# A change to a kernel

A Trainium2 kernel in Tile. Each change is traced through the code before it is run; then its result is given, and at the end why.

## The inputs

From the reference program:

~~~python
D_MODEL = 1024
BATCH = 1
SEQ = 256
DEPTH = 2
GRID_W = 64
CTX_LEN = 256
EPS = 1e-6
NEG_INF = -1e30
W_A = 256
W_B = 256
W_C = 256
W_D = 256
D_MIX = W_A + W_B + W_C + W_D
N_GROUPS = 4
GROUP_W = D_MIX // N_GROUPS
CONV_A = 3
CONV_B = 31
CHUNK = 128
H_C = 4
DH_C = W_C // H_C
H_D = 4
DH_D = W_D // H_D
WIN_R = 8
WIN_C = 16
OFF_A = 0
OFF_B = OFF_A + 3 * W_A
OFF_C = OFF_B + 2 * W_B
OFF_D = OFF_C + 2 * W_C
OFF_KV = OFF_D + W_D
IN_COLS = OFF_D + 3 * W_D
D_FF = 2816
N_EXPERTS = 8
TOP_K = 2
D_FF_EXPERT = 3584
MOE_BLOCK = 128
N_DENSE = (DEPTH + 1) // 2
N_MOE = DEPTH // 2
kernel_name = "hybrid_headgroup_dit_moe"
_drawn_inputs = setup_inputs
def setup_inputs(seed: int = 0) -> dict:
    key = jax.random.key(seed)
    ks = jax.random.split(key, 32)
    L = DEPTH
    def nrm(k, shape, scale):
        return jax.random.normal(k, shape, jnp.float32) * scale
    return {
        "x": nrm(ks[0], (BATCH, SEQ, D_MODEL), 1.0),
        "c": nrm(ks[1], (BATCH, D_MODEL), 1.0),
        "ctx": nrm(ks[2], (BATCH, CTX_LEN, D_MODEL), 1.0),
        "c_ctx": nrm(ks[3], (D_MODEL,), 1.0),
        "w_mod": nrm(ks[4], (L, D_MODEL, 6 * D_MODEL), 0.5 * D_MODEL ** -0.5),
        "b_mod": nrm(ks[5], (L, 6 * D_MODEL), 0.01),
        "norm1_g": 1.0 + nrm(ks[6], (L, D_MODEL), 0.1),
        "norm2_g": 1.0 + nrm(ks[7], (L, D_MODEL), 0.1),
        "w_in": nrm(ks[8], (L, D_MODEL, IN_COLS), D_MODEL ** -0.5),
        "conv_a_w": nrm(ks[9], (L, CONV_A, W_A), CONV_A ** -0.5),
        "conv_b_w": nrm(ks[10], (L, CONV_B, W_B), CONV_B ** -0.5),
        "conv_b_b": nrm(ks[11], (L, W_B), 0.02),
        "conv_ln_g": 1.0 + nrm(ks[12], (L, W_B), 0.1),
        "conv_ln_b": nrm(ks[13], (L, W_B), 0.1),
        "sgu_ln_g": 1.0 + nrm(ks[14], (L, W_C), 0.1),
        "sgu_ln_b": nrm(ks[15], (L, W_C), 0.1),
        "sgu_w": nrm(ks[16], (L, H_C, CHUNK, CHUNK), CHUNK ** -0.5),
        "sgu_b": 1.0 + nrm(ks[17], (L, H_C, CHUNK), 0.1),
        "rpb": nrm(ks[18], (L, H_D, 2 * WIN_R - 1, 2 * WIN_C - 1), 0.1),
        "group_g": 1.0 + nrm(ks[19], (L, D_MIX), 0.1),
        "w_out": nrm(ks[20], (L, D_MIX, D_MODEL), D_MIX ** -0.5),
        "ffn_w1": nrm(ks[21], (N_DENSE, D_MODEL, D_FF), D_MODEL ** -0.5),
        "ffn_w3": nrm(ks[22], (N_DENSE, D_MODEL, D_FF), D_MODEL ** -0.5),
        "ffn_w2": nrm(ks[23], (N_DENSE, D_FF, D_MODEL), D_FF ** -0.5),
        "router_w": nrm(ks[24], (N_MOE, D_MODEL, N_EXPERTS), D_MODEL ** -0.5),
        "router_b": nrm(ks[25], (N_MOE, N_EXPERTS), 0.01),
        "moe_w1": nrm(ks[26], (N_MOE, N_EXPERTS, D_MODEL, D_FF_EXPERT), D_MODEL ** -0.5),
        "moe_w3": nrm(ks[27], (N_MOE, N_EXPERTS, D_MODEL, D_FF_EXPERT), D_MODEL ** -0.5),
        "moe_w2": nrm(ks[28], (N_MOE, N_EXPERTS, D_FF_EXPERT, D_MODEL), D_FF_EXPERT ** -0.5),
        "final_g": 1.0 + nrm(ks[29], (D_MODEL,), 0.1),
    }
def setup_inputs(seed=0):
    import zlib
    import numpy as np
    out = dict(_drawn_inputs(seed))
    spreads = {}
    factors = {'conv_b_b': 5.878,
     'sgu_ln_g': 3.414,
     'sgu_ln_b': 3.205,
     'sgu_b': 3.734,
     'rpb': 8.0,
     'router_b': 6.232}
    for name, (base, spread) in spreads.items():
        noise = np.random.default_rng([zlib.crc32(name.encode()), seed]).standard_normal(out[name].shape)
        drawn = base * np.exp(spread * noise) if base else spread * noise
        out[name] = __import__('jax').numpy.asarray(drawn.astype(out[name].dtype))
    for name, factor in factors.items():
        out[name] = (out[name] * factor).astype(out[name].dtype)
    return out
~~~

## The kernel

This version passes the check below. Parts that the changes do not touch are left out, as marked.

~~~python
from contextlib import ExitStack
import concourse.bass as bass
import concourse.tile as tile
from concourse import mybir
from concourse.bass import ds
from concourse._compat import with_exitstack
F32 = mybir.dt.float32
F32R = mybir.dt.float32r
I32 = mybir.dt.int32
AF = mybir.ActivationFunctionType
OP = mybir.AluOpType
AX = mybir.AxisListType
P = 128
D = 1024
KD = 8
NFF = 22
NE = 8
NSL = 7
# ... lines 19 to 28 left out
def tile_hybrid_headgroup_dit_moe(ctx: ExitStack, tc: tile.TileContext, a, out: bass.AP):
    nc = tc.nc
    cp = ctx.enter_context(tc.tile_pool(name="cp", bufs=1))
    pp = ctx.enter_context(tc.tile_pool(name="pp", bufs=1, space=bass.MemoryType.PSUM))
# ... lines 33 to 39 stand in the diff
    oT = oM2 + M2N
    oR = oT + NTMP * 512
    def fa(o, *shape):
# ... lines 43 to 49 left out
            v = v.rearrange("p (a b c) -> p a b c", a=shape[0], b=shape[1])
        return v
    def ra(o, *shape):
# ... lines 53 to 59 stand in the diff
    xs = fa(0, 4, D)
    G = [fa(4096 + i * D, D) for i in range(4)]
    tmp_n = [0]
    def tmp(*shape):
        i = tmp_n[0] % NTMP
        tmp_n[0] += 1
        return fa(oT + i * 512, *shape)
# ... lines 67 to 76 stand in the diff
    chunks = []
    raw_of = {}
    raw_j = []
    def w_dma(n=None):
        while free_slots and st["dma"] < (len(plan) if n is None else n):
            j = st["dma"]
            o = free_slots.pop(0)
            raw_of[j] = o
            src = plan[j][1]
            nc.sync.dma_start(o, src() if callable(src) else src)
# ... lines 87 to 96 stand in the diff
            free_slots.remove(o)
    def w_split(n):
        while st["split"] < min(n, len(chunks) if LIM[0] is None else LIM[0]):
            i = st["split"]
            j, c = chunks[i]
            while raw_j and raw_j[0] < j and len(plan[raw_j[0]]) == 3:
                r = raw_j.pop(0)
                plan[r][2](raw_of[r].rearrange("p (a b) -> p a b", a=2))
                release(r)
            if j >= st["dma"]:
                w_dma()
            if j >= st["dma"]:
# ... lines 109 to 130 stand in the diff
    GRP = {"bg": 0, "cg": 1, "xa": 2, "ba": 3, "bgate": 4, "cu": 5, "cv": 6, "q": 7, "k": 8, "v": 9}
    def p_win(l, g):
        plan.append((("win", l, g), a["w_in"][l, GRP[g]]))
    def p_mod(l, n):
        for r in range(2):
            plan.append((("mod", l, n), a["w_mod"][l, n, r]))
    def p_modr(l, b):
        plan.append((("modr", l, b), a["w_modt"][l, b], lambda raw: mod_rows(l, b, raw)))
    def p_wout(l, order):
        for j in order:
            plan.append((("wout", l, j), a["w_out"][l, j]))
    ident = cp.tile([P, P], F32, name="ident")
    tri = cp.tile([P, P], F32, name="tri")
    ones = cp.tile([P, P], F32, name="ones")
    iota = cp.tile([P, 256], F32, name="iota")
    sel_ = cp.tile([P, 256], F32, name="sel")
    pv = cp.tile([P, 2, NPV], F32, name="pv")
    lc = cp.tile([P, 1280], F32, name="lc")
    cc = cp.tile([P, 8, 2], F32, name="cc")
    cs32 = cp.tile([P, 8, 32], F32, name="cs32")
    rw = cp.tile([P, 8, NE], F32, name="rw")
    rb = cp.tile([P, NE], F32, name="rb")
    modT = [cp.tile([P, 48, 2], F32, name=f"modT{l}") for l in range(2)]
    small = cp.tile([P, 272], F32, name="small")
    ti = cp.tile([P, 16], I32, name="ti")
# ... lines 156 to 168 left out
    def load_lc(l, eng):
        eng.dma_start(sgu_g, a["sgu_ln_g"][l:l + 1].to_broadcast([P, 256]))
        eng.dma_start(sgu_b, a["sgu_ln_b"][l:l + 1].to_broadcast([P, 256]))
        for h in range(4):
            eng.dma_start(sgu_bias[(h % 2) * 64:(h % 2) * 64 + 64, h // 2, :],
                                a["sgu_b"][l, h:h + 1].to_broadcast([64, P]))
        eng.dma_start(sgu_w, a["sgu_w"][l])
    bgs = []
    def pump(n=1):
        for _ in range(n):
            for g in list(bgs):
# ... lines 180 to 183 left out
    def drain(g):
        for _ in g:
# ... lines 186 to 205 left out
        for _ in range(n):
            nc.tensor.matmul(b[:, 0:P], ones, ones, start=True, stop=True)
    def mod_slice(l, n, want, each=None):
        kind, half = divmod(n, 2)
        ps = bank("acc" if n < 4 else "mm")
        for r in range(2):
# ... lines 212 to 215 left out
            raw = raw_of[j].rearrange("p (a b) -> p a b", a=4)
            for q in range(4):
                nc.tensor.matmul(ps[32 * q:32 * q + 32], cs32[:, 4 * r + q, :], raw[:, q], start=r == 0, stop=r == 1,
                                 skip_group_check=True)
# ... lines 220 to 243 left out
        for hf in range(2):
# ... lines 245 to 265 left out
    def g_row(l, blk, slot, s=LAT, late=False):
        bs = [bank(), bank()]
# ... lines 268 to 270 left out
        for hf in range(2):
# ... lines 272 to 277 left out
    class H:
        def __init__(self, h, l):
            self.h, self.l = h, l
        def cols(self, o, n):
            return H(self.h[:, :, o:o + n], self.l[:, :, o:o + n])
    def row_norm(tbs, xn_o):
        ss = sm(len(tbs))
# ... lines 285 to 293 left out
        for _ in norm_steps(*args):
# ... lines 295 to 310 left out
    def t_block(key, h, n, tag="mm"):
        ps = bank(tag)[:, 0:n]
        wh, wl = w_next(key)
# ... lines 314 to 316 left out
    class T_pair:
# ... lines 318 to 320 left out
        def go(self, b, *ks):
# ... lines 322 to 324 left out
            wh, wl = self.ws[b]
            for k in ks:
                mm3(self.ps[b], wh[:, k * P:k * P + P], wl[:, k * P:k * P + P], h.h[:, k], h.l[:, k], k == 0, k == KD - 1)
    def v_group(key, hs, tag="acc"):
        accs = [bank(tag)[:, 0:256] for _ in hs]
        for c in range(2):
            wh, wl = w_next(key)
# ... lines 332 to 337 left out
    class Mix:
# ... lines 339 to 344 left out
        def part(self, o, n=256):
# ... lines 346 to 348 left out
        def two(self, o, s):
# ... lines 350 to 384 left out
        def conv(self, acc, pad, name, b, nk, bias, k0=0, k1=None):
# ... lines 386 to 395 left out
        def ln_rows(self, src, dst):
            n = len(src)
            mv = sm(2 * n)
            for i in range(n):
                bs = sm(6)
# ... lines 401 to 493 left out
        def gen_d(self, streams, tag="acc"):
            items = [(s, p, qb) for p in range(2) for qb in range(2) for s in range(len(streams))]
# ... lines 496 to 530 left out
            def pv_(it):
# ... lines 532 to 537 left out
                for j in range(n):
                    v = kvs[j // 2][1]
                    for hh in range(2):
                        h = 2 * p_ + hh
                        nc.tensor.matmul(bk[hh * 64:hh * 64 + 64, qb * P:qb * P + P], v[:, j % 2, h * 64:h * 64 + 64],
                                         pts[it, hh][:, j * P:j * P + P], start=j == 0, stop=j == n - 1,
                                         skip_group_check=True)
# ... lines 545 to 574 left out
    def w_out(l, order, yn, mid=None):
        accs = [bank("acc") for _ in range(4)]
        n = 0
        for j in order[:3]:
            for c in range(2):
                k = 2 * j + c
                wh, wl = w_next(("wout", l, j))
# ... lines 582 to 590 left out
    def residual(accs, s, g, sq):
        ss = sm(4)
# ... lines 593 to 613 left out
    def hid(s, f):
# ... lines 615 to 617 left out
    HS = 8192
    def ffn13(h, first):
# ... lines 620 to 625 left out
        for f in range(NFF):
            if f == 0:
                ws = [w_next(("ffn13", f), b) for b in range(2)]
                ps = [bank() for _ in range(2)]
                for q in (LAT, CTX):
# ... lines 631 to 633 left out
                    for (wh, wl), p in zip(ws, ps):
                        for k in range(KD):
                            mm3(p[:, q * 256:q * 256 + 256], wh[:, k * P:k * P + P], wl[:, k * P:k * P + P],
                                hq.h[:, k], hq.l[:, k], k == 0, k == KD - 1)
                fin(*ps, f)
            else:
                p1, p3 = [t_block(("ffn13", f), h, 512) for _ in range(2)]
                fin(p1, p3, f)
    def ffn2(s):
        accs = []
        hs = {}
        def prep(f):
            if f >= NFF:
                return
            o = HS + (f % 3) * 512
            hh, hl = ra(o, 256), ra(o + 256, 256)
            nc.scalar.copy(hh, hid(s, f))
            nc.vector.tensor_sub(hl, hid(s, f), hh)
            hs[f] = (hh, hl)
# ... lines 653 to 655 left out
        accs += [bank("acc") for _ in range(4)]
        for f in range(NFF - 2):
            prep(f + 2)
            wh, wl = w_next(("ffn2", f // 2))
            hh, hl = hs.pop(f)
            for t in range(2):
                for hf in range(2):
                    mm3(accs[2 * t + hf], hh[:, t * P:t * P + P], hl[:, t * P:t * P + P],
                        wh[:, hf * 512:hf * 512 + 512], wl[:, hf * 512:hf * 512 + 512], f == 0, False)
            yield
        last_tile(("ffn2", NFF // 2 - 1), accs, [hs.pop(NFF - 2), hs.pop(NFF - 1)])
# ... lines 667 to 675 left out
    for i, g in enumerate(WIN0):
# ... lines 677 to 680 left out
    for _ in range(2):
# ... lines 682 to 684 left out
    for f in range(NFF):
        plan.append((("ffn13", f), a["ffn13"][f]))
# ... lines 687 to 692 left out
    for ps in range(2):
        for j in range(NFF // 2):
# ... lines 695 to 697 left out
            plan.append((("ffn2", j), a["ffn_w2"][j]))
    for g in ("cg", "xa", "k", "v", "bg"):
        p_win(1, g)
# ... lines 701 to 706 stand in the diff
        if p == 0:
            return a[w][0, i, r]
        o = (i * 2 + r) * P
        return lambda: a[w].rearrange("e i r p c -> e (i r p) c")[ds(expert_of[p](), 1), o:o + P].rearrange("e p c -> p (e c)")
    def p_moe(w, g):
        for r in range(2):
            plan.append(((w, *divmod(g, NSL)), moe_tile(w, *divmod(g, NSL), r)))
    for g in range(LAST + 2):
        if g <= LAST:
            ws = [("moe_w1", g), ("moe_w3", g), ("moe_w2", g - 1)]
            if g in (NSL, (NE - 1) * NSL):
                ws = ws[2:] + ws[:2]
            for w, h in ws:
                if h >= 0:
                    p_moe(w, h)
# ... lines 722 to 735 stand in the diff
    man = ctx.enter_context(ExitStack())
    man.enter_context(tc.manual_schedule())
    nc.sync.dma_start(cc, a["cc"])
    nc.sync.dma_start(xs[:, 2:4], a["x"][:, 2:4])
    nc.sync.dma_start(xs[:, 0:2], a["x"][:, 0:2])
    nc.scalar.dma_start(ident, a["cst"][:, 0:128])
    w_dma()
# ... lines 743 to 746 left out
    nc.scalar.activation(cs32[:, :, 0:2], cc, AF.Silu)
    g0 = [(CTX, 1), (LAT, 0)]
    XT = fa(oM1, 8, 512)
    hT = H(ra(0, 8, 512), ra(4096, 8, 512))
    xn0 = {}
    def flip_x(s, kk):
        b = bank()
        for i in range(2):
            for t in range(2):
                o = i * 256 + t * P
                k = 2 * kk + i
                nc.tensor.transpose(b[:, o:o + P], xn0[s][t][:, k * P:k * P + P], ident)
        nc.scalar.copy(XT[:, 2 * kk:2 * kk + 2, s * 256:s * 256 + 256], b.rearrange("p (a b) -> p a b", a=2))
    def modulate(*ks):
        hs = [tmp(512) for _ in ks]
        for k, h32 in zip(ks, hs):
# ... lines 763 to 770 left out
        for k, h32 in zip(ks, hs):
# ... lines 772 to 782 left out
    w_split(1)
# ... lines 784 to 786 left out
    w_split(2)
# ... lines 788 to 792 left out
    w_split(3)
# ... lines 794 to 796 left out
    w_split(4)
# ... lines 798 to 802 left out
    for i, g in enumerate(WIN0):
        key = ("win", 0, g)
# ... lines 805 to 845 left out
    assert all(o is not csb_slot for o in raw_of.values())
# ... lines 847 to 854 left out
    for _ in steps:
# ... lines 856 to 865 left out
    for f, _ in enumerate(f2):
# ... lines 867 to 871 left out
    h1l = H(ra(0, 8, 256), ra(2048, 8, 256))
    yn_c = H(ra(4096, 8, 256), ra(6144, 8, 256))
# ... lines 874 to 878 left out
    for f in range(EARLY):
        next(f2)
        if f >= EARLY - 2:
            for _ in range(4):
                next(steps, None)
    for _ in steps:
# ... lines 885 to 887 left out
    for g in WIN1:
        key = ("win", 1, g)
        if g == "cv":
            m1.evac_v(g, v_group(key, [h1l.cols(t * P, P) for t in range(2)], "mm"))
            pump()
        else:
            for b in range(2):
                m1.evac(g, b, t_block(key, h1l, 256))
                pump()
        if g == "ba":
            bgs.append(m1.gen_b(3))
        if g == "cu":
            bgs.append(m1.gen_c())
# ... lines 901 to 907 left out
    assert plan[raw_j[0]][0][0] == "moe_w1"
    kept.remove(csb_slot)
    free_slots.append(csb_slot)
    xn = res_norm(accs, CTX, G[3], oM2 + 3584)
    free_slots.append(fa(4096 + 2048, 2048))
    h1c = yn_c
    bias_fin = load_bias(1, oM2, oM2 + 2048, nc.gpsimd)
    free_slots.append(fa(0, 2048))
# ... lines 916 to 919 left out
    free_slots.append(fa(oM2 + 3584, 2048))
    for b in range(2):
        m1.evac("xa", b, t_block(("win", 1, "xa"), h1l, 256, "acc"))
    kc, vc = fa(oM2 + 2560, 2, 256), fa(oM2 + 3072, 2, 256)
    for b in range(2):
        ps = bank()
        wh, wl = w_next(("win", 1, "k"))
        for i, h in enumerate((h1l, h1c)):
            for k in range(KD):
                mm3(ps[:, i * 256:i * 256 + 256], wh[:, k * P:k * P + P], wl[:, k * P:k * P + P], h.h[:, k], h.l[:, k],
                    k == 0, k == KD - 1)
        nc.scalar.copy(m1.kT()[:, b], ps[:, 0:256])
        nc.scalar.copy(kc[:, b], ps[:, 256:512])
    accs = v_group(("win", 1, "v"), [h1l.cols(t * P, P) for t in range(2)] + [h1c.cols(t * P, P) for t in range(2)])
# ... lines 934 to 939 stand in the diff
        nc.tensor.matmul(b[:, 0:NE], modT[1][:, 24 + k, 1:2].to_broadcast([P, P]), rw[:, k, :], start=k == 0, stop=k == 7)
    nc.vector.tensor_add(rb, rb, b[:, 0:NE])
    nc.vector.tensor_tensor(rw, rw, modT[1][:, 32:40, 1:2].to_broadcast([P, 8, NE]), op=OP.mult)
    before = lc[:, 1024:1024 + NE * NE].rearrange("p (a b) -> p a b", a=NE)
    for e in range(NE):
        nc.vector.tensor_scalar(before[:, e], iota[:, 0:NE], float(e), None, op0=OP.is_lt)
    gd = m1.gen_d([(0, [(kc, vc), (m1.kT(), m1.v())], bias)], "mm")
    next(gd)
    yn1 = H(ra(0, 8, 256), ra(2048, 8, 256))
# ... lines 949 to 958 left out
    def mid(n):
        for _ in range((2, 2, 2, 1, 1, 0)[n - 1]):
# ... lines 961 to 963 left out
        if n == 3:
            m1.split_y(0, yn1)
            for o in (oM1 + 2048, oM1 + 4096, oM1 + 6144):
                free_slots.append(fa(o, 2048))
        if n == 5:
# ... lines 969 to 978 stand in the diff
    route = cp.tile([P, 9, 2, NE], F32, name="route")
    lg, rank, oh1, oh2, mk, gt, pos, t1 = [route[:, i] for i in range(8)]
    ss = sm(4)
    lps = bank("acc")
    xT = {}
    def turn(t, half):
        b = bank()
        for kk in range(4):
            k = 4 * half + kk
            nc.tensor.transpose(b[:, kk * P:kk * P + P], xs[:, 2 + t, k * P:k * P + P], ident)
        xT[t, half] = fa(oT + 3072 + (2 * t + half) * 512, 4, P)
        nc.scalar.copy(xT[t, half], b.rearrange("p (a b) -> p a b", a=4))
# ... lines 991 to 995 left out
    for t in range(2):
        for hf in range(2):
            tm = ybuf[hf]
# ... lines 999 to 1002 left out
            nc.scalar.activation(xn[:, t, c], x, AF.Square, accum_out=ss[:, 2 * t + hf:2 * t + hf + 1])
            turn(t, hf)
            if prev is not None:
                logits(*prev)
            prev = (t, hf)
    logits(*prev)
# ... lines 1009 to 1014 stand in the diff
        nc.vector.scalar_tensor_tensor(lg[:, t], lps[:, t * NE:t * NE + NE], r[:, t:t + 1], rb, op0=OP.mult, op1=OP.add)
    gr, eq = [ybuf[i][:, 0:2 * NE * NE].rearrange("p (t e j) -> p t e j", t=2, e=NE) for i in range(2)]
    for t in range(2):
        hi = lg[:, t][:, None, :].to_broadcast([P, NE, NE])
        lo = lg[:, t][:, :, None].to_broadcast([P, NE, NE])
        nc.vector.tensor_tensor(eq[:, t], hi, lo, op=OP.is_equal)
# ... lines 1021 to 1025 left out
    bk = bank("acc")
    nc.tensor.matmul(bk[:, 0:2 * NE], tri, mk.rearrange("p a b -> p (a b)"), start=True, stop=False, skip_group_check=True)
    nc.tensor.matmul(bk[:, NE:2 * NE], ones, mk[:, 0], start=False, stop=True, skip_group_check=True)
# ... lines 1029 to 1036 left out
    cnt = cp.tile([P, NE], I32, name="cnt")
    cmax = cp.tile([P, 1], I32, name="cmax")
    eidx, first_n, last_n = ti[:, 8:16], ti[:, 6:7], ti[:, 7:8]
    nc.vector.tensor_copy(first_n, bk[:, 2 * NE:2 * NE + 1])
    posp, gtp, over = lg, rank, mk[:, 0]
    def gates():
# ... lines 1043 to 1049 left out
        key, at, room, w1 = sm(NE), sm(NE), sm(NE), [iota[:, P + 64 * i:P + 64 * i + 64].rearrange("p (a b) -> p a b", a=NE) for i in range(2)]
        def keys():
            nc.vector.scalar_tensor_tensor(key, bk[:, 2 * NE:3 * NE], 8.0, iota[:, 0:NE], op0=OP.mult, op1=OP.subtract)
            nc.vector.tensor_scalar(key[:, 0:1], key[:, 0:1], 8192.0, None, op0=OP.add)
            for p, r in enumerate(RANK):
                nc.gpsimd.memset(at[:, p:p + 1], float(r))
                nc.gpsimd.memset(room[:, p:p + 1], 64.0 if p in NAT else 128.0)
        def ranks():
            nc.vector.tensor_tensor(w1[0], key[:, None, :].to_broadcast([P, NE, NE]), key[:, :, None].to_broadcast([P, NE, NE]),
                                    op=OP.is_gt)
            nc.vector.tensor_reduce(oh1[:, 0], w1[0], axis=AX.X, op=OP.add)
        def places():
            nc.vector.tensor_tensor(w1[0], oh1[:, 0][:, None, :].to_broadcast([P, NE, NE]),
                                    at[:, :, None].to_broadcast([P, NE, NE]), op=OP.is_equal)
        def pick(dst, src):
            nc.vector.tensor_tensor(w1[1], w1[0], src[:, None, :].to_broadcast([P, NE, NE]), op=OP.mult)
            nc.vector.tensor_reduce(dst, w1[1], axis=AX.X, op=OP.add)
        def numbers():
            pick(oh2[:, 0], iota[:, 0:NE])
            nc.vector.tensor_copy(eidx, oh2[:, 0])
        def counts():
            nc.vector.tensor_copy(oh2[:, 1], bk[:, 2 * NE:3 * NE])
            pick(over, oh2[:, 1])
            nc.vector.tensor_copy(last_n, over[:, NE - 1:NE])
# ... lines 1074 to 1079 left out
        def gate_halves():
            for hf in range(2):
                hp = slice(64 * hf, 64 * hf + 64)
                nc.scalar.copy(gn[hp], G[1][hp, 512 * hf:512 * hf + 512])
# ... lines 1084 to 1092 left out
    regs = {}
    def number(p):
        def get():
            if p not in regs:
                regs[p] = nc.values_load(eidx[0:1, p:p + 1], engines=(mybir.EngineType.SP,), min_val=0, max_val=NE - 1)
            return regs[p]
        return get
    def place(p):
        return ([x[:, t, p:p + 1] for t in range(2)] for x in ((posp, gtp) if p else (pos, gt)))
    def run(fs):
# ... lines 1103 to 1116 stand in the diff
                    nc.tensor.matmul(b, xn[:, t, k * P:k * P + P], o[t][:, 0:64], start=t == 0, stop=t == 1)
# ... lines 1118 to 1124 stand in the diff
            def product(k=k, v=v):
                v["b"] = bank()[:, 0:P]
                for t in range(2):
                    nc.tensor.matmul(v["b"], xn[:, t, k * P:k * P + P], o[t], start=t == 0, stop=t == 1)
            def high(k=k, v=v):
                sc, bi = modT[1][:, 32 + k, 1:2], modT[1][:, 24 + k, 1:2]
                v["h32"] = hbuf[k % len(hbuf)][:, 0:P]
                nc.scalar.activation(v["h32"], v["b"], AF.Identity, scale=sc, bias=bi)
                nc.scalar.activation(h.h[:, k], v["b"], AF.Identity, scale=sc, bias=bi)
            def low(k=k, v=v):
# ... lines 1135 to 1149 stand in the diff
    def plan_late(fs, at):
        for f, i in zip(fs, at):
            while len(agenda) <= i:
                agenda.append([])
            agenda[i].append(f)
    def moe_next(key):
        r = w_next(key)
        if agenda:
# ... lines 1158 to 1173 stand in the diff
        return j, raw_of[j].rearrange("p (a b) -> p a b", a=4)
# ... lines 1175 to 1213 stand in the diff
        yh, yl = ra(HS, 512), ra(HS + 512, 512)
        r = [lambda: nc.vector.scalar_tensor_tensor(ya, ya, g, gn, op0=OP.mult, op1=OP.mult), lambda: nc.scalar.copy(yh, ya), lambda: nc.vector.tensor_sub(yl, ya, yh)]
        for hf in range(2):
            hp = slice(64 * hf, 64 * hf + 64)
            for t in range(2):
                w = {}
                def product(hp=hp, t=t, w=w):
                    w[0] = bank()
                    nc.tensor.matmul(w[0], v[hp, t * P:t * P + P], yl[hp], start=True, stop=False)
                    nc.tensor.matmul(w[0], v[hp, t * P:t * P + P], yh[hp], start=False, stop=True)
                def add(hf=hf, t=t, w=w):
                    x = xs[:, 2 + t, 512 * hf:512 * hf + 512]
                    nc.vector.tensor_add(x, x, w[0])
                r += [product, add]
        return r
    def up(e, i, h, nxt):
        b1, b3 = bank(), bank()
        for w, b in (("moe_w1", b1), ("moe_w3", b3)):
            for c in range(4):
                wh, wl = nxt((w, e, i))
                for kk in range(2):
                    k = 2 * c + kk
                    mm3(b, h.h[:, k], h.l[:, k], wh[:, kk * 512:kk * 512 + 512], wl[:, kk * 512:kk * 512 + 512],
                        k == 0, k == 7)
            if w == "moe_w1":
                s = sbuf[i % 2]
                nc.scalar.activation(s, b1, AF.Silu)
        nc.vector.tensor_mul(s, s, b3)
        return s
    def flip(g, s):
        b = bank()
        for j in range(4):
            nc.tensor.transpose(b[:, j * P:j * P + P], s[:, j * P:j * P + P], ident)
        o = HT + (g % 2) * 1024
        hh, hl = ra(o, 512), ra(o + 512, 512)
        nc.scalar.copy(hh, b)
        nc.vector.tensor_sub(hl, b, hh)
        return hh, hl
    def down(e, i, hth, ya, nxt):
        hh, hl = hth
        for c in range(4):
            wh, wl = nxt(("moe_w2", e, i))
            for jj in range(2):
                j = c // 2 * 2 + jj
                mm3(ya[c % 2], hh[:, j * P:j * P + P], hl[:, j * P:j * P + P], wh[:, jj * 512:jj * 512 + 512],
                    wl[:, jj * 512:jj * 512 + 512], i == 0 and j == 0, i == NSL - 1 and j == 3)
    def scatter(ya, v, g, o2=HS):
        r = []
        for hf in range(2):
            c = slice(hf * 512, hf * 512 + 512)
            o = (HS, o2)[hf]
            yh, yl = ra(o, 512), ra(o + 512, 512)
            w = {}
            def weigh(hf=hf, c=c):
                nc.vector.scalar_tensor_tensor(ya[hf], ya[hf], g, G[1][:, c], op0=OP.mult, op1=OP.mult)
            def high(hf=hf, yh=yh):
                nc.scalar.copy(yh, ya[hf])
            def low(hf=hf, yh=yh, yl=yl):
                nc.vector.tensor_sub(yl, ya[hf], yh)
            r += [weigh, high, low]
            for t in range(2):
                def product(t=t, yh=yh, yl=yl, w=w):
                    w[t] = bank()
                    nc.tensor.matmul(w[t], v[:, t * P:t * P + P], yl, start=True, stop=False)
                    nc.tensor.matmul(w[t], v[:, t * P:t * P + P], yh, start=False, stop=True)
                def add(t=t, c=c, w=w):
                    nc.vector.tensor_add(xs[:, 2 + t, c], xs[:, 2 + t, c], w[t])
                r += [product, add]
# ... lines 1282 to 1298 stand in the diff
    SC = [2, 6, 6, 14, 15, 18, 19]
    SCAT = SC + [x + 20 for x in SC]
    GATH = [0] + [9 + 8 * k + d for k in range(KD) for d in (0, 1, 1)]
# ... lines 1302 to 1422 stand in the diff
        def nxt(key):
            w, _, i = key
            n = wd["n"]
            wd["n"] += 1
            c = n % 2
            if c == 0:
                r = rest_r[0]
                flat = a[w].rearrange("e i r p c -> e (i r p) c")
                nc.sync.dma_start(raws[(n // 2) % 2],
# ... lines 1432 to 1438 stand in the diff
        return nxt
    rest_r = [0]
    rv = nc.values_load(cmax[0:1, 0:1], min_val=0, max_val=256)
    with tc.If(rv > 0):
        for p in range(NE):
            nc.vector.tensor_scalar(posp[:, :, p], posp[:, :, p], 64.0 if p in NAT else 128.0, None, op0=OP.subtract)
        cf = route[:, 8, 0]
        with tc.For_i(0, NE, 1) as reg:
            ov = nc.values_load(cnt[0:1, 0:1], min_val=0, max_val=256)
            with tc.If(ov > 0):
                ev = nc.values_load(eidx[0:1, 0:1], min_val=0, max_val=NE - 1)
                o = one_hot(0)
                for t in range(2):
                    nc.vector.tensor_scalar(o[t], iota[:, 0:P], posp[:, t, 0:1], None, op0=OP.is_equal)
                run(gather(0, o))
                yb = [bank("acc") for _ in range(2)]
                nxt = rest_next(ev)
                for i in range(NSL):
                    s = up(0, i, hg[0], nxt)
                    hth = flip(i, s)
                    down(0, i, hth, yb, nxt)
                v, gg = slots(0, o, [gtp[:, t, 0:1] for t in range(2)])
                run(scatter(yb, v, gg))
# ... lines 1462 to 1467 left out
        for t in range(2):
            for hf in range(2):
                ends(t, hf)
    r = inv_rms(ss)
# ... lines 1472 to 1475 left out
def _lay(inp):
    import numpy as np
    g = {k: np.asarray(v) for k, v in inp.items()}
# ... lines 1479 to 1494 left out
    for name in PV:
# ... lines 1496 to 1500 left out
        pvs.append(v.reshape(P, 2, -1))
# ... lines 1502 to 1512 left out
    st = np.clip(col - 8, 0, 48)[:, None]
# ... lines 1514 to 1543 left out
~~~

## The check

Each version is built for the chip and then run in the instruction-level simulator with its race detector on. The run must end, and the outputs must be finite and agree with the reference within bounds. A version can fail by a data race, a semaphore race, a deadlock, NaN or inf, wrong values, a read of memory that it has not written, or a refusal by the build. The simulator fills memory that was never written with NaN and refuses most reads of bytes that still belong to an earlier tile. Tile gives a tile its slot at its first write; tiles of one tag take their slots in the order in which the code first writes them, while other ready work may be reordered; a deadlock over slots is found when the kernel is built.

## Change 1, to the kernel above

~~~diff
--- before.py
+++ after.py
@@ -33,7 +33,10 @@
     NR = 4
     NTMP = 10
     M1N, M2N = 4672, 5632
-    RA = cp.tile([P, 17920], F32R, name="RA")
+    def piece(i, dt=F32R):
+        return cp.tile([P, RW[i]], dt, name=f"R{i}", tag=f"R{i}", bufs=1)
+    RO, RW = (0, 4096, 8192, 9728, 11776, 13824, 15872), (4096, 4096, 1536, 2048, 2048, 2048, 2048)
+    RA = [piece(i) for i in range(7)]
     FA = cp.tile([P, 8192 + M1N + M2N + NTMP * 512 + NR * 2048], F32, name="FA")
     oM1 = 8192
     oM2 = oM1 + M1N
@@ -53,7 +56,9 @@
         n = 1
         for s in shape:
             n *= s
-        v = RA[:, o:o + n]
+        i = max(i for i in range(7) if RO[i] <= o)
+        assert o + n <= RO[i] + RW[i]
+        v = RA[i][:, o - RO[i]:o - RO[i] + n]
         if len(shape) == 2:
             v = v.rearrange("p (a b) -> p a b", a=shape[0])
         return v
@@ -67,10 +72,10 @@
     def bank(tag="mm"):
         return pp.tile([P, 512], F32, tag=tag, name=tag, bufs=4)
     W_O = 9728
-    NW = [4]
+    NW = 4
     LESS = [3]
     LIM = [None]
-    wbuf = [(ra(W_O + i * 2048, 1024), ra(W_O + i * 2048 + 1024, 1024)) for i in range(4)]
+    wbuf = []
     plan = []
     free_slots = [fa(oR + i * 2048, 2048) for i in range(NR)]
     st = {"dma": 0, "split": 0, "use": 0}
@@ -87,10 +92,25 @@
             st["dma"] += 1
     def release(j):
         o = raw_of.pop(j)
-        if o not in kept:
+        if not any(o is x for x in kept):
             free_slots.append(o)
         w_dma()
     kept = []
+    lent = []
+    def lend(*pieces):
+        for i in pieces:
+            RA[i] = piece(i, F32)
+            for o in range(0, RW[i], 2048):
+                t = RA[i][:, o:o + 2048]
+                lent.append(t)
+                kept.append(t)
+                free_slots.append(t)
+        w_dma()
+    def take_back(*pieces):
+        for t in lent:
+            assert not any(t is x for x in list(raw_of.values()) + free_slots)
+        for i in pieces:
+            RA[i] = piece(i)
     def keep(o):
         kept.append(o)
         if o in free_slots:
@@ -109,22 +129,17 @@
                 break
             o = raw_of[j]
             raw = o[:, c * 1024:c * 1024 + 1024]
-            if i >= len(wbuf):
-                wbuf.append(wbuf[i - NW[0]])
-            wh, wl = wbuf[i]
+            wh, wl = [ra(W_O + i % NW * 2048 + k * 1024, 1024) for k in range(2)]
+            wbuf.append((wh, wl))
             nc.scalar.copy(wh, raw)
             nc.vector.tensor_sub(wl, raw, wh)
             st["split"] += 1
             if c == 1:
                 release(j)
-    def w_more(wh, wl):
-        assert st["split"] >= NW[0] and len(wbuf) == st["split"]
-        wbuf.append((wh, wl))
-        NW[0] += 1
     def w_next(key, less=0):
         i = st["use"]
         assert plan[chunks[i][0]][0] == key, (plan[chunks[i][0]][0], key)
-        w_split(i + NW[0] - less - LESS[0])
+        w_split(i + NW - less - LESS[0])
         assert i < st["split"]
         st["use"] += 1
         return wbuf[i]
@@ -701,6 +716,8 @@
     p_wout(1, (1, 2, 0, 3))
     LAST = NE * NSL - 1
     NAT = (1, 3, 5)
+    TWO = (0, NE - 1)
+    RAW = NAT + TWO
     RANK = (0, 7, 1, 6, 2, 5, 3, 4)
     expert_of = {}
     def moe_tile(w, p, i, r):
@@ -722,14 +739,13 @@
         else:
             p_moe("moe_w2", g - 1)
     for j, entry in enumerate(plan):
-        if entry[0][0] in ("modr", "mod") or entry[0][0].startswith("moe") and entry[0][1] in NAT:
+        if entry[0][0] in ("modr", "mod") or entry[0][0].startswith("moe") and entry[0][1] in RAW:
             raw_j.append(j)
         else:
             chunks += [(j, 0), (j, 1)]
     def first_chunk(p):
         return [plan[j][0][1] == p and plan[j][0][0].startswith("moe") for j, _ in chunks].index(True)
-    LIM[0] = first_chunk(0)
-    ring = wbuf[0:4]
+    LIM[0] = first_chunk(2)
     spare = [fa(4096, 2048), fa(4096 + 2048, 2048)]
     free_slots += spare
     kept += spare
@@ -934,6 +950,9 @@
     m1.evac_v("v", accs[0:2])
     for t in range(2):
         nc.scalar.copy(vc[:, t], accs[2 + t])
+    RA[1] = piece(1, F32)
+    free_slots += [RA[1][:, 0:2048], RA[1][:, 2048:4096]]
+    w_dma()
     mod_rows_end(1, 16, 24, LAT, "norm2_g")
     b = bank()
     for k in range(KD):
@@ -969,10 +988,11 @@
             m1.split_y(3, yn1)
     accs = w_out(1, (1, 2, 0, 3), yn1, mid)
     free_slots.append(fa(oM1, 2048))
+    lend(3, 4, 5, 6, 0)
     ctx.enter_context(tc.manual_schedule())
     sbuf = ybuf = [lc[:, i * 512:i * 512 + 512] for i in range(2)]
     hbuf = [lc[:, 1024 + i * P:1024 + i * P + P] for i in range(2)]
-    HG, HT = 0, 6144
+    HG, HT = 0, 2048
     xn = fa(oT, 2, D)
     pvf = pv.rearrange("p a b -> p (a b)")
     oh = [[x[:, t * P:t * P + P] for t in range(2)] for x in (pvf, sel_)]
@@ -1009,6 +1029,7 @@
     g2_out = g_row(1, 40, 1, late=True)
     r = inv_rms(ss)
     free_slots.append(fa(oT + 3072, 2048))
+    w_dma()
     for t in range(2):
         nc.scalar.activation(xn[:, t], xs[:, 2 + t], AF.Copy, scale=r[:, t:t + 1])
     for t in range(2):
@@ -1103,14 +1124,16 @@
         for f in fs:
             f()
     hts, hg = {}, {}
-    gsb = cp.tile([P, NE], F32, name="gsb")
+    gsb = cp.tile([P, NE + 1], F32, name="gsb")
     hns = [ybuf[0].rearrange("p (a b) -> p a b", a=8)] + [fa(4096, 8, 64)] * (NE - 1)
+    hn_2 = ybuf[1].rearrange("p (a b) -> p a b", a=8)
+    oh_2 = hbuf
     sn = [fa(4096 + 512 + i * 256, 256) for i in range(2)]
     gn = fa(oT + 2560, 512)
     hidn = [fa(oT + 2048 + i * 256, 256) for i in range(2)]
-    def gather(e, o, nat=False):
+    def gather(e, o, nat=False, part=0):
         if nat:
-            hn = hns[e]
+            hn = hn_2 if part else hns[e]
             def product(k):
                 b = bank()[:, 0:64]
                 for t in range(2):
@@ -1118,7 +1141,7 @@
                 nc.scalar.activation(hn[:, k], b, AF.Identity, scale=modT[1][:, 32 + k, 1:2], bias=modT[1][:, 24 + k, 1:2])
             nothing = lambda: None
             return [f for k in range(KD) for f in (lambda k=k: product(k), nothing, nothing)]
-        h = hg[e] = H(ra(HG + e % 2 * 2048, 8, P), ra(HG + e % 2 * 2048 + 1024, 8, P))
+        h = hg[e] = H(ra(HG, 8, P), ra(HG + 1024, 8, P))
         steps = []
         for k in range(KD):
             v = {}
@@ -1135,15 +1158,16 @@
                 nc.vector.tensor_sub(h.l[:, k], v["h32"], h.h[:, k])
             steps += [product, high, low]
         return steps
-    def slots(e, o_, gcol):
+    def slots(e, o_, gcol, part=0):
         b = bank()
         for t in range(2):
             nc.tensor.transpose(b[:, t * P:t * P + P], o_[t], ident)
         for t in range(2):
             nc.tensor.matmul(b[:, 256:257], o_[t], gcol[t], start=t == 0, stop=t == 1)
-        v = ra(HS + 1024 + (e % 2) * 256, 256)
+        v = ra(HS + 1024 + (e + part) % 2 * 256, 256)
         nc.scalar.copy(v, b[:, 0:256])
-        g = gsb[:, e:e + 1]
+        c = NE if part else e
+        g = gsb[:, c:c + 1]
         nc.vector.tensor_copy(g, b[:, 256:257])
         return v, g
     agenda = []
@@ -1158,16 +1182,7 @@
             run(agenda.pop(0))
         return r
     def raw_tile(key):
-        if key[1] in (0, NE - 1):
-            i = st["use"]
-            assert i == st["split"]
-            j = chunks[i][0]
-            for c in range(2):
-                if i + c >= len(wbuf):
-                    wbuf.append(wbuf[i + c - NW[0]])
-            st["use"] = st["split"] = i + 2
-        else:
-            j = raw_j.pop(0)
+        j = raw_j.pop(0)
         assert plan[j][0] == key
         if j >= st["dma"]:
             w_dma()
@@ -1175,39 +1190,47 @@
     def step():
         if agenda:
             run(agenda.pop(0))
-    def up_nat(p, i):
-        b1, b3 = bank(), bank()
-        hn = hns[p]
-        for w, b in (("moe_w1", b1), ("moe_w3", b3)):
+    def up_nat(p, i, two):
+        bs = [bank(), bank()]
+        ss = []
+        for w, b in zip(("moe_w1", "moe_w3"), bs):
             for r in range(2):
                 j, raw = raw_tile((w, p, i))
                 for q in range(4):
                     k = 4 * r + q
-                    for c in range(2):
-                        nc.tensor.matmul(b[64 * c:64 * c + 64, 0:256], hn[:, k], raw[:, q, 256 * c:256 * c + 256],
-                                         start=k == 0, stop=k == 7, skip_group_check=True)
+                    for n, hn in enumerate((hns[p], hn_2)[0:1 + two]):
+                        for c in range(2):
+                            nc.tensor.matmul(b[64 * c:64 * c + 64, 256 * n:256 * n + 256], hn[:, k],
+                                             raw[:, q, 256 * c:256 * c + 256], start=k == 0, stop=k == 7,
+                                             skip_group_check=True)
                     if q % 2:
                         step()
                 release(j)
             if w == "moe_w1":
-                s = sn[i % 2]
-                nc.scalar.activation(s, b1[:, 0:256], AF.Silu)
-        nc.vector.tensor_mul(s, s, b3[:, 0:256])
-        return s
-    def flip_nat(g, s):
-        b = bank()
-        for j in range(2):
-            nc.tensor.transpose(b[:, j * P:j * P + P], s[:, j * P:j * P + P], ident)
-        nc.scalar.copy(hidn[g % 2], b[:, 0:256])
-        return hidn[g % 2]
-    def down_nat(p, i, hid, ya):
+                for n in range(1 + two):
+                    ss.append(sn[n if two else i % 2])
+                    nc.scalar.activation(ss[n], b[:, 256 * n:256 * n + 256], AF.Silu)
+        for n in range(1 + two):
+            nc.vector.tensor_mul(ss[n], ss[n], b[:, 256 * n:256 * n + 256])
+        return ss
+    def flip_nat(g, ss, two):
+        hs = []
+        for n, s in enumerate(ss):
+            b = bank()
+            for j in range(2):
+                nc.tensor.transpose(b[:, j * P:j * P + P], s[:, j * P:j * P + P], ident)
+            hs.append(hidn[n if two else g % 2])
+            nc.scalar.copy(hs[n], b[:, 0:256])
+        return hs
+    def down_nat(p, i, hs, yas):
         for r in range(2):
             j, raw = raw_tile(("moe_w2", p, i))
             for jj in range(2):
-                for hf in range(2):
-                    nc.tensor.matmul(ya[64 * hf:64 * hf + 64, :], hid[:, jj * P + 64 * r:jj * P + 64 * r + 64],
-                                     raw[:, 2 * hf + jj], start=i == 0 and r == 0 and jj == 0,
-                                     stop=i == NSL - 1 and r == 1 and jj == 1, skip_group_check=True)
+                for hid_, ya in zip(hs, yas):
+                    for hf in range(2):
+                        nc.tensor.matmul(ya[64 * hf:64 * hf + 64, :], hid_[:, jj * P + 64 * r:jj * P + 64 * r + 64],
+                                         raw[:, 2 * hf + jj], start=i == 0 and r == 0 and jj == 0,
+                                         stop=i == NSL - 1 and r == 1 and jj == 1, skip_group_check=True)
                 step()
             release(j)
     def scatter_nat(ya, v, g):
@@ -1282,17 +1305,17 @@
         return r
     def one_hot(e):
         return oh[e % 2]
-    def fetch(e, nat):
-        o = one_hot(e)
+    def fetch(e, nat, part=0):
+        o = oh_2 if part else one_hot(e)
         def hot():
             for t, c in enumerate(list(place(e))[0]):
                 if nat:
                     nc.vector.tensor_scalar(o[t].rearrange("p (a b) -> p a b", a=2),
-                                            iota[:, 0:64][:, None, :].to_broadcast([P, 2, 64]), c, None, op0=OP.is_equal)
+                                            iota[:, 64 * part:64 * part + 64][:, None, :].to_broadcast([P, 2, 64]), c, None,
+                                            op0=OP.is_equal)
                 else:
                     nc.vector.tensor_scalar(o[t], iota[:, 0:P], c, None, op0=OP.is_equal)
-        return [hot] + gather(e, o, nat)
-    w_more(ra(4096, 1024), ra(5120, 1024))
+        return [hot] + gather(e, o, nat, part)
     run(fetch(0, True))
     for p in range(1, NE):
         expert_of[p] = number(p)
@@ -1302,121 +1325,106 @@
     GATH_1 = [24] + [28 + 6 * k + d for k in range(KD) for d in (0, 1, 1)]
     SCAT_N = [2, 6, 6, 14, 15, 18, 19, 34, 35, 38, 39]
     ya = {}
-    def lower(g, nat):
+    def lower(g, nat, two=False):
         e1, i1 = divmod(g, NSL)
         if i1 == 0:
-            ya[e1] = bank("acc") if nat else [bank("acc") for _ in range(2)]
+            ya[e1] = [bank("acc") for _ in range(1 + two if nat else 2)]
         if nat:
             down_nat(e1, i1, hts.pop(g), ya[e1])
         else:
             down(e1, i1, hts.pop(g), ya[e1], moe_next)
         if i1 == 4:
-            sl[0] = slots(e1, one_hot(e1), list(place(e1))[1])
+            gc = list(place(e1))[1]
+            sl[:] = [slots(e1, one_hot(e1), gc)] + ([slots(e1, oh_2, gc, 1)] if two else [])
         if i1 == NSL - 1 and 0 < e1 < NE - 2:
             scat(e1, nat)
     def scat(e1, nat):
-        plan_late((scatter_nat if nat else scatter)(ya[e1], *sl[0]), SCAT_N if nat else SCAT)
-    def body(g, nat):
+        plan_late(scatter_nat(ya[e1][0], *sl[0]) if nat else scatter(ya[e1], *sl[0]), SCAT_N if nat else SCAT)
+    def body(g, nat, two=False):
         e, i = divmod(g, NSL)
-        s = up_nat(e, i) if nat else up(e, i, hg[e], moe_next)
+        s = up_nat(e, i, two) if nat else up(e, i, hg[e], moe_next)
         if g and g - 1 in hts:
-            lower(g - 1, nat if i else e - 1 in NAT)
-        if g == 0 and not nat:
-            plan_late([lambda: hts.update({0: flip(0, s)})], [3])
-        else:
-            hts[g] = flip_nat(g, s) if nat else flip(g, s)
-    sl = [None]
+            lower(g - 1, nat if i else e - 1 in RAW, two)
+            if i == 0 and 1 < e < NE - 1 and nat:
+                lend(3, 4, 5, 6)
+        hts[g] = flip_nat(g, s, two) if nat else flip(g, s)
+    sl = []
     def state():
-        return dict(st), dict(raw_of), list(free_slots), list(wbuf), dict(hts), dict(ya), list(sl), list(raw_j), dict(regs)
+        return dict(st), dict(raw_of), list(free_slots), list(raw_j), dict(hts), dict(ya), dict(regs), list(agenda), list(sl)
     def back(x):
-        for d, v in zip((st, raw_of, hts, ya, regs), (x[0], x[1], x[4], x[5], x[8])):
+        for d, v in zip((st, raw_of, hts, ya, regs), (x[0], x[1], x[4], x[5], x[6])):
             d.clear()
             d.update(v)
-        for l, v in zip((free_slots, wbuf, sl, raw_j), (x[2], x[3], x[6], x[7])):
+        for l, v in zip((free_slots, raw_j, agenda, sl), (x[2], x[3], x[7], x[8])):
             l[:] = v
-    def scat_now(p, nat, more=None):
-        at = [0, 1, 2, 3, 4, 3, 5, 3, 6, 3, 7] if nat else [0, 1, 2, 3, 4, 3, 5, 1, 2, 3, 4, 6, 5, 7]
-        plan_late(scatter_nat(ya[p], *sl[0]) if nat else scatter(ya[p], *sl[0], HG), at)
+    def scat_now(p, more=None):
+        at = [0, 1, 2, 3, 4, 3, 5, 3, 6, 3, 7]
+        for n, (y, (v, g)) in enumerate(zip(ya[p], sl)):
+            plan_late(scatter_nat(y, v, g), [8 * n + x for x in at])
         if more is not None:
-            plan_late(more, [4, 5, 6, 7])
+            plan_late(more, [8 * len(sl) + x for x in (-4, -3, -2, -1)])
         for fs in agenda:
             run(fs)
         del agenda[:]
-    def first_place(nat):
-        assert st["use"] == st["split"] == LIM[0] == first_chunk(0)
-        LIM[0] = first_chunk(2)
-        if not nat:
-            first = fetch(0, False)
-            first[0]()
-            w_split(st["use"] + NW[0])
-            hbuf.extend([ybuf[i][:, j * P:j * P + P] for i in range(2) for j in range(2)])
-            run(first[1:])
-            del hbuf[2:]
+    def first_place(two):
+        if two:
+            run(fetch(0, True, 1))
         plan_late(gates(), range(2, 22))
         plan_late(fetch(1, True), GATH_1)
         for i in range(NSL):
-            body(i, nat)
-        lower(NSL - 1, nat)
+            body(i, True, two)
+        lower(NSL - 1, True, two)
         for fs in agenda:
             run(fs)
         del agenda[:]
-        scat_now(0, nat)
-    fn = nc.values_load(first_n[0:1, 0:1], min_val=0, max_val=256)
-    saved, ends_at, limit = state(), [], LIM[0]
-    with tc.If(fn > 64) as cmp:
-        first_place(False)
-    ends_at.append(state())
-    back(saved)
-    LIM[0] = limit
-    with cmp.Else():
-        first_place(True)
-    ends_at.append(state())
-    for x in (0, 1, 2, 3, 7):
-        u, v = (list(y[x].items()) if isinstance(y[x], dict) else y[x] for y in ends_at)
-        assert len(u) == len(v) and all(c is d or c == d or isinstance(c, tuple) and c[0] == d[0] and c[1] is d[1]
-                                        for c, d in zip(u, v)), x
+        scat_now(0)
+    def either(count, way):
+        n = nc.values_load(count[0:1, 0:1], min_val=0, max_val=256)
+        saved, ends_at = state(), []
+        with tc.If(n > 64) as cmp:
+            way(True)
+        ends_at.append(state())
+        back(saved)
+        with cmp.Else():
+            way(False)
+        ends_at.append(state())
+        for x in range(4):
+            u, v = (list(y[x].items()) if isinstance(y[x], dict) else y[x] for y in ends_at)
+            assert len(u) == len(v) and all(c is d or c == d or isinstance(c, tuple) and c[0] == d[0] and c[1] is d[1]
+                                            for c, d in zip(u, v)), x
+    either(first_n, first_place)
+    take_back(0)
     regs.clear()
-    LIM[0] = first_chunk(NE - 1)
+    LIM[0] = None
     for g in range(NSL, (NE - 1) * NSL):
         e, i = divmod(g, NSL)
         if i == 0:
-            if e < NE - 2:
-                plan_late(fetch(e + 1, e + 1 in NAT), GATH)
-            else:
-                plan_late(fetch(e + 1, False), [0] + [9 + 4 * k + d for k in range(KD) for d in (0, 1, 1)])
-                plan_late(fetch(e + 1, True), [45] + [49 + 4 * k + d for k in range(KD) for d in (0, 1, 1)])
+            plan_late(fetch(e + 1, e + 1 in RAW), GATH)
         body(g, e in NAT)
         if e in NAT and i == NSL - 1:
-            w_split(st["use"] + NW[0])
+            take_back(3, 4, 5, 6)
+            w_split(st["use"] + NW)
     lower((NE - 1) * NSL - 1, False)
     for fs in agenda:
         run(fs)
     del agenda[:]
+    lend(3, 4, 5, 6)
     fg, xg, sq, ss = fa(0, D), fa(oR + 4096, 2, D), fa(oR + 6144, 2, D), sm(4)
     def ends(t, hf):
         c = slice(hf * 512, hf * 512 + 512)
         nc.scalar.activation(sq[:, t, c], xs[:, 2 + t, c], AF.Square, accum_out=ss[:, 2 * t + hf:2 * t + hf + 1])
         nc.gpsimd.tensor_tensor(xg[:, t, c], xs[:, 2 + t, c], fg[:, c], op=OP.mult)
-    def last_place(nat):
-        assert st["use"] == LIM[0] == st["split"]
+    def last_place(two):
         scat(NE - 2, False)
-        if not nat:
-            LIM[0] = None
-            run(fetch(NE - 1, False)[:1])
-            w_split(st["use"] + NW[0])
+        if two:
+            run(fetch(NE - 1, True, 1))
         for i in range(NSL):
-            body((NE - 1) * NSL + i, nat)
-        lower(LAST, nat)
+            body((NE - 1) * NSL + i, True, two)
+        lower(LAST, True, two)
         nc.gpsimd.dma_start(fg, a["final_g"].to_broadcast([P, D]))
-        scat_now(NE - 1, nat, [lambda t=t, hf=hf: ends(t, hf) for hf in range(2) for t in range(2)])
-    ln = nc.values_load(last_n[0:1, 0:1], min_val=0, max_val=256)
-    saved, limit = state(), LIM[0]
-    with tc.If(ln > 64) as cmp:
-        last_place(False)
-    back(saved)
-    LIM[0] = limit
-    with cmp.Else():
-        last_place(True)
+        scat_now(NE - 1, [lambda t=t, hf=hf: ends(t, hf) for hf in range(2) for t in range(2)])
+    either(last_n, last_place)
+    take_back(3, 4, 5, 6)
     raws = [fa(oR, 2048), fa(oR + 2048, 2048)]
     wd = {"n": 0}
     def rest_next(reg):
@@ -1432,7 +1440,7 @@
                                   flat[ds(reg, 1), (i * 2 + r) * P:(i * 2 + r + 1) * P].rearrange("e p c -> p (e c)"))
                 rest_r[0] ^= 1
             raw = raws[(n // 2) % 2][:, c * 1024:c * 1024 + 1024]
-            wh, wl = ring[n % 4]
+            wh, wl = [ra(W_O + n % 4 * 2048 + k * 1024, 1024) for k in range(2)]
             nc.scalar.copy(wh, raw)
             nc.vector.tensor_sub(wl, raw, wh)
             return wh, wl
~~~

### Trace

1. The hunks in order.
- `RA` becomes seven tiles tagged `R0`..`R6`, bufs=1. `ra` picks the piece and asserts the range.
- `NW` becomes the constant 4. `wbuf` starts empty, and `release` tests `kept` by identity.
- `lend`/`take_back` swap a piece's dtype under the same tag. `w_split` forms its views on the spot, and `w_more` goes.
- `TWO`/`RAW` send experts at places 0 and 7 down the raw path. `LIM[0] = first_chunk(2)`.
- `RA[1]` becomes F32 ring space after the `v` group. `lend(3, 4, 5, 6, 0)` follows `w_out`. `HG, HT = 0, 2048`, and a `w_dma()` is added.
- `gsb` gains a column. `hn_2` is `ybuf[1]` and `oh_2` is `hbuf`. `gather`, `slots` and `fetch` take `part`.
- `up_nat` and `flip_nat` take `two`, and `down_nat` takes the lists `hs` and `yas`; the second half of an expert goes in columns 256:512 of the same two `mm` banks.
- `lower`, `body`, `scat_now` and both place functions are rewritten, and `either` is new. `rest_next` uses `ra(W_O + ...)`.

2. Space. 4096+4096+1536+4*2048 = 17920 elements, the old size. `gsb` grows by one F32 column.

3. Does every printed `ra` range stay inside one piece? `ra(0, 8, 512)` and `ra(4096, 8, 512)` fill pieces 0 and 1. `HS + 2*512 + 256` plus 256 ends at 9728, the end of piece 2. `slots` ends at 8192+1024+256+256 = 9728. `HT` covers 2048..4095 and `HG` 0..2047. W views fill half pieces. All fit.

4. Single `HG`: could gathering e+1 overwrite the `h` of e? Full gathers now occur only for places 2, 4 and 6, fetched during 1, 3 and 5, which read `hns`. In the rest loop there is one at a time, tracked by Tile. No overlap of two live values.

5. Stale views over `RA[1]`. `h1c` is last read in `v_group(("win", 1, "v"), ...)`, before `piece(1, F32)`. The later `yn1` lies in piece 0. The omitted lines 949-958 and 961-963 are not judged.

6. Stale W views. The first lend follows `w_out`, and `LIM[0] = first_chunk(2)` stops splitting at the last wout chunk, as `first_chunk(0)` did before, because places 0 and 1 add no chunks. At g=21 (place 3), `lower(20)` runs `w_next` and may ask for place-4 chunks. Those tiles lie about 36 plan entries further on, while the ring has roughly 15 slots, so `j >= st["dma"]` breaks out. The lend then replaces pieces with no live view.

7. `take_back` asserts. A lent slot is in `kept`, so `release` drops it: one use each. Place 0 consumes 42 raw tiles against about 20 slots, so all six lent slots are gone before `take_back(0)`. For place 3, the four slots filled at g=21 hold tiles at most about 19 ahead, consumed by g=27. For place 7 there are 42 tiles again. The asserts hold.

8. Raw order. At g=7 and g=49 the plan puts `moe_w2` of g-1 first, matching `lower` at the end of `first_place` and before `either(last_n, ...)`. At g=14 the order is w1, w3, then w2 of 13; `up` takes chunks and then `down_nat` pops the raw. Keys match. Both arms of `either` pop and release identically, so the comparison of entries 0..3 passes.

9. Does `oh_2 = hbuf` clash with `before`? `before` is lc 1024:1088, made for routing. The old fetch of place 0 already overwrote `hbuf` ahead of `gates()`. `ybuf[1]` was likewise overwritten by `up` while gates ran. The omitted gate lines remain unseen.

10. `scat_now` with two halves. Adds fall at agenda entries 4..7 and 12..15, and the ends at 12..15, each after its add. Four products at entry 3 use the four `mm` banks. `v` for parts 0 and 1 sits in different 256-column slots. Ordered correctly.

11. `down_nat`, two: each half has its own `acc` bank, and `hf` splits partitions 0-63 and 64-127. No two groups share a bank and a quadrant.

12. `up_nat`, two: is the same true here? `b` is one bank. The loop is q outer, then n, then c:
`nc.tensor.matmul(b[64 * c:64 * c + 64, 256 * n:256 * n + 256], hn[:, k], ..., start=k == 0, stop=k == 7, skip_group_check=True)`.
Trip k=0:
- n=0 c=0: start, partitions 0-63, columns 0:256, bits set.
- n=0 c=1: the same on partitions 64-127.
- n=1 c=0: start, partitions 0-63, columns 256:512.
The Trainium skill's PSUM page states that a `first_mm` matmul clears the written bits over the whole 2 KiB bank in the quadrants it writes, not only its own columns. So the bits of columns 0:256 in quadrants 0-1 are cleared; n=1 c=1 does the same to quadrants 2-3.

13. Trip k=1: n=0 comes without start, finds its bits clear, and overwrites, so the k=0 product is lost. It sets the bits again. n=1 accumulates, since its bits stayed set. Middle trip k=4: both halves accumulate. Last trip k=7: columns 0:256 hold the sum over k=1..7, and columns 256:512 hold k=0..7. The first 64 tokens thus lose 128 of the 1024 contraction rows, in both `moe_w1` and `moe_w3`, for all seven slices. The result is finite and wrong in the hidden values.

14. Does a line close it? No memset precedes, and start is not limited to n=0. `skip_group_check=True` silences the group check. Other shared banks differ: `ffn13` at f=0 finishes one column half before starting the next, and `gen_d` interleaves only different partition halves. The old `up_nat` had n=0 only.

15. Is the arm reached? `n > 64` needs expert 0's count, or that of place 7 (rank 4 by count, with expert 0 forced to rank 0), to exceed 64. 256 tokens with top 2 over 8 experts average exactly 64, and counts spread around it. At least one of two such counts above 64 is more likely than not, but the printed lines do not fix it.

16. Forecast. No build refusal or race is found in the printed lines. The interleaved starts in one bank give wrong finite sums whenever either two-part arm runs. A pass remains possible only if both counts are at most 64. Wrong values are expected.

Verdict before the run: it gives wrong values (chance of passing: 22 in 100).

### Result

The version passed the check.

## Why change 1 passed

A near version read memory that it had not written, or went out of bounds:

~~~text
RuntimeError: Attempt to read data for sbuf tensor gsb_5880 (id: 38) accessed memory that's uninitialized
~~~

From that version to this one:

~~~diff
--- before.py
+++ after.py
@@ -1351,10 +1351,10 @@
     sl = []
     def state():
-        return dict(st), dict(raw_of), list(free_slots), list(raw_j), dict(hts), dict(ya), dict(regs), list(agenda)
+        return dict(st), dict(raw_of), list(free_slots), list(raw_j), dict(hts), dict(ya), dict(regs), list(agenda), list(sl)
     def back(x):
         for d, v in zip((st, raw_of, hts, ya, regs), (x[0], x[1], x[4], x[5], x[6])):
             d.clear()
             d.update(v)
-        for l, v in zip((free_slots, raw_j, agenda), (x[2], x[3], x[7])):
+        for l, v in zip((free_slots, raw_j, agenda, sl), (x[2], x[3], x[7], x[8])):
             l[:] = v
     def scat_now(p, more=None):
~~~

The easiest thing to break is Python state carried across the two traced arms. Tracing `way(True)` for place 7 runs `sl[:] = [slots(...)] + ...`, so `sl[0]` names `gsb` column 7. The Else arm of `last_place` begins with `scat(NE - 2, False)`, which needs place 6's `v` and column 6. `list(sl)` in `state()` and `(free_slots, raw_j, agenda, sl)` in `back` restore them.

The near version lacks exactly this. Its Else arm would scatter place 6 with column 7, which at that point only the untaken If arm would have written; the Else arm writes it itself only later, at `i1 == 4`. That matches the uninitialized read of `gsb`. `first_place` cannot fail this way, because it refills `sl` at `i1 == 4` before `scat_now(0)`. The near run therefore likely took the last Else arm, with `last_n` at most 64.

The deciding rule is from the code: build-time state that names data written in one arm must be restored before the other arm is traced, where that arm reads it before writing it.

The pass does not clear the two-part arms. In `up_nat`, the `n=1` start falls in the same bank and quadrants as `n=0`'s open sum. By the Trainium skill's PSUM page it clears those bits, so the k=0 product is lost. Whether the first two-part arm ran is not shown; that arm on a chip is not run.

The trace in hindsight. Step 15 went wrong. It called at least one count above 64 "more likely than not", having conceded that the printed lines do not fix it, and step 16 forecast wrong values from that. An average of exactly 64 gives no such evidence. Place 7 holds rank 4, the middle of the seven experts other than expert 0, which may well be at most 64.

Steps 12 and 13 read the bank rule correctly, and the passing version still has that hazard. What the pass leaves open is whether a two-part arm ran with these inputs, or whether the simulator clears less than the page states.

Step 8 compared only entries 0..3 of `state()` and never asked about entry 8, `sl`. The printed `scat(NE - 2, False)` at the head of both arms reads `sl[0]`, and tracing the first arm replaces it. `x[8]` in `back` closes that risk. Step 7's "about 20 slots" and step 6's "roughly 15" were not counted.

To carry over. When both arms of a runtime branch are traced from shared Python state, check that whatever the second arm reads before writing is restored, where the first arm's value would name data that only the first arm writes. A fault that shows only when one arm runs needs evidence that the inputs take that arm before a failure is forecast.
